# A change to a kernel

A Trainium2 kernel in Tile. Each change is traced through the code before it is run; then its result is given, and at the end why.

## The inputs

From the reference program:

~~~python
D_MODEL = 1024
BATCH = 1
SEQ = 256
DEPTH = 2
N_A_LAYERS = (DEPTH + 1) // 2
N_B_LAYERS = DEPTH - N_A_LAYERS
GDN_HEADS = 8
GDN_HEAD_DIM = 128
GDN_WIDTH = GDN_HEADS * GDN_HEAD_DIM
GDN_CONV = 4
GDN_CHUNK = 64
NSA_HEADS = 16
NSA_GROUPS = 4
NSA_HPG = NSA_HEADS // NSA_GROUPS
NSA_HEAD_DIM = 64
NSA_WIDTH = NSA_HEADS * NSA_HEAD_DIM
CMP_BLOCK = 32
CMP_STRIDE = 16
CMP_HIDDEN = 2 * NSA_HEAD_DIM
SEL_BLOCK = 64
TOP_N = 16
WINDOW = 512
Q_BLOCK = 128
N_BRANCHES = 3
N_KV_PARTS = 2 * N_BRANCHES
REL_BUCKETS = 32
REL_MAX_DIST = 128
MOE_GROUPS = 4
MOE_EXPERTS_PER_GROUP = 4
MOE_EXPERTS = MOE_GROUPS * MOE_EXPERTS_PER_GROUP
MOE_TOP_K = 2
MOE_HIDDEN = 256
DEEPNORM_ALPHA = (2 * DEPTH) ** 0.25
DEEPNORM_BETA = (8 * DEPTH) ** -0.25
LN_EPS = 1e-5
NORM_EPS = 1e-6
NEG_INF = -1e30
HEAD_DIM = 64
A_Q_HEADS = 8
A_KV_HEADS = 2
WINDOW_2 = 128
B_HEADS = 8
WIN_ROWS = 8
WIN_COLS = 16
QCOLS = 16
KCOLS = QCOLS + WIN_COLS
C_Q_HEADS = 8
C_KV_HEADS = 2
A_Q = A_Q_HEADS * HEAD_DIM
def setup_inputs(seed=0):
    out = dict(first_inputs(seed))
    for name, value in second_inputs(seed + 1).items():
        if name != "x":
            out[name + "_2"] = value
    return out
def setup_inputs(seed=0):
    import zlib
    import numpy as np
    out = dict(_drawn_inputs(seed))
    spreads = {}
    factors = {'gdn_norm_w': 8.0,
     'cmp_k_pos': 8.0,
     'cmp_v_pos': 3.503,
     'ln_mix_g': 2.679,
     'ln_ffn_g': 3.301,
     'moe_b_grp': 5.711,
     'moe_b_rt': 8.0,
     'ffn1_norm_2': 4.687,
     'mix_norm_2': 8.0,
     'sink_a_2': 8.0,
     'rpb_b_2': 4.922,
     'qnorm_c_2': 8.0,
     'knorm_c_2': 8.0,
     'ffn2_norm_2': 4.97,
     'final_norm_2': 2.734}
    for name, (base, spread) in spreads.items():
        noise = np.random.default_rng([zlib.crc32(name.encode()), seed]).standard_normal(out[name].shape)
        drawn = base * np.exp(spread * noise) if base else spread * noise
        out[name] = jnp.asarray(drawn.astype(out[name].dtype))
    for name, factor in factors.items():
        out[name] = (out[name] * factor).astype(out[name].dtype)
    return out
~~~

## The kernel

This version passes the check below. Parts that the changes do not touch are left out, as marked.

~~~python
import math
from contextlib import ExitStack
import numpy as np
import concourse.bass as bass
import concourse.tile as tile
from concourse import mybir
F32 = mybir.dt.float32
F32R = mybir.dt.float32r
I32 = mybir.dt.int32
AF = mybir.ActivationFunctionType
OP = mybir.AluOpType
AX = mybir.AxisListType
PSUM = bass.MemoryType.PSUM
D = 1024
KB = 8
T = 256
# ... lines 17 to 20 left out
CAP = 64
# ... lines 22 to 25 left out
_o = 48
for _e in range(1, 17):
    if _e < 16:
        MOE_GU[_e] = _o
        _o += 32
    if _e > 1:
        MOE_DN[_e - 1] = _o
        _o += 16
VEC = {}
for _i, _n in enumerate(["lmg0", "lmb0", "lfg0", "lfb0", "lmg1", "lmb1", "lfg1", "lfb1",
                         "f1n0", "mxn0", "f2n0", "f1n1", "mxn1", "f2n1", "fin"]):
    VEC[_n] = 8 * _i
NVEC = 120
class K:
    def __init__(s, nc, tc, I, ctx):
        s.nc, s.tc, s.I = nc, tc, I
        pool = lambda name, bufs, **k: ctx.enter_context(tc.tile_pool(name=name, bufs=bufs, **k))
        s.cp = pool("const", 1)
        s.ring = pool("ring", 4)
        s.hp = pool("hres", 1)
        s.xp = pool("xsplit", 1)
        s.sp = pool("small", 2)
        s.dp = pool("dram", 1, space=bass.MemoryType.DRAM)
        s.ps = pool("ps", 5, space=PSUM)
        s.pg = pool("pg", 3, space=PSUM)
        s.W = I["W"]
        s.chunk = 0
        s.raws = []
        s.groups = []
        s.stops = [2 * c for c in (MOE_AT[0], MOE_AT[0] + 48, MOE_AT[1], MOE_AT[1] + 48, I["W"].shape[0])]
        s.cur = None
        s.split_by = lambda g: "AV"
        s.ngroup = 0
        s.ahead = 2
        s.clock = 0
        s.queue = []
        s.pump = None
        s.ones = s.cp.tile([128, 128], F32, name="ones")
        nc.gpsimd.memset(s.ones, 1.0)
        s.mhalf = s.cp.tile([128, 3], F32, name="mhalf")
        nc.gpsimd.memset(s.mhalf, -0.5)
    def consts(s):
        s.ident = s.const("ident", [128, 128])
        s.vecs = s.const("vecs", [128, NVEC])
    def const(s, name, shape, pool=None, eng=None):
        t = (pool or s.cp).tile(shape, F32, name="c_" + name)
        (eng or s.nc.scalar).dma_start(t, s.I[name])
        return t
    def table(s, name):
        s.tc.keep_in_program_order(s.nc.scalar.preload_act_table_set(name))
    def bank(s, big=False):
        return (s.pg if big else s.ps).tile([128, 512], F32, name="bankg" if big else "bank")
    def later(s, n, fn):
        s.queue.append((s.clock + n, fn))
    def tick(s):
        s.clock += 1
        due = [q for q in s.queue if q[0] <= s.clock]
        s.queue = [q for q in s.queue if q[0] > s.clock]
        for _, fn in due:
            fn()
        if s.pump is not None:
            s.pump()
    def flush(s):
        while s.queue:
            s.clock += 1
            due = [q for q in s.queue if q[0] <= s.clock]
            s.queue = [q for q in s.queue if q[0] > s.clock]
            for _, fn in due:
                fn()
    @staticmethod
    def pipeline(units, lags):
        for n in range(len(units) + lags[-1]):
            for i, lag in enumerate(lags):
                if 0 <= n - lag < len(units):
                    units[n - lag][i]()
            yield
    def load(s):
        while len(s.raws) < RAW - 1 and s.chunk < 2 * s.W.shape[0]:
            c, half = divmod(s.chunk, 2)
            r = s.ring.tile([128, 1024], F32, name="wraw", bufs=RAW)
            s.nc.sync.dma_start(r, s.W[c][:, half * 1024:(half + 1) * 1024])
            s.chunk += 1
            s.raws.append(r)
    def fill(s):
        nc = s.nc
        s.load()
        while len(s.groups) < s.ahead and s.ngroup < s.stops[0]:
            r = s.raws.pop(0)
            wh = s.ring.tile([128, 1024], F32R, name="wh")
            wl = s.ring.tile([128, 1024], F32R, name="wl")
            by = s.split_by(s.ngroup)
            s.ngroup += 1
            if by[0] == "A":
                nc.scalar.activation(wh, r, AF.Copy)
            else:
                (nc.gpsimd if by[0] == "P" else nc.vector).tensor_copy(wh, r)
            (nc.gpsimd if by[1] == "P" else nc.vector).tensor_sub(wl, r, wh.bitcast(F32))
            s.groups.append((wh, wl))
            s.load()
    def go_on(s, ins=None):
        s.stops.pop(0)
        if ins is None:
            return s.fill()
        with s.tc.issue_after(ins.ins):
            s.fill()
    def nb(s, n=1):
        if s.cur is None or s.cur[1] == 8:
            s.fill()
            s.cur = [s.groups.pop(0), 0]
            s.fill()
        (wh, wl), b = s.cur
        assert b + n <= 8
        s.cur[1] = b + n
        sl = slice(b * 128, (b + n) * 128)
        return wh[:, sl], wl[:, sl]
    def mm3(s, out, w, x, start, stop, **k):
        (wh, wl), (xh, xl) = w, x
        mm = s.nc.tensor.matmul
        mm(out, wh, xh, start=start, stop=False, **k)
        mm(out, wh, xl, start=False, stop=False, **k)
        mm(out, wl, xh, start=False, stop=stop, **k)
    def tile1(s, kbs, x, N, tick=True, mid=False):
        ps = s.bank(True)
        for kb in range(kbs):
            s.mm3(ps[:, :N], s.nb(), x(kb), kb == 0, kb == kbs - 1)
            if mid and kb == kbs // 2 - 1:
                s.tick()
        if tick:
            s.tick()
        return ps[:, :N]
    def linear(s, mts, kbs, x, N):
        for mt in mts:
            yield mt, s.tile1(kbs, x, N)
    def rsqrt(s, x, n, mul, eps, out=None):
        v = s.nc.vector
        P = x.shape[0]
        a = s.sp.tile([128, n], F32, name="rs_a%d" % n)[:P]
        if n <= 3:
            y = s.sp.tile([128, n], F32, name="rs_y%d" % n)[:P]
            v.tensor_scalar(a, x, mul, eps, op0=OP.mult, op1=OP.add)
            s.nc.gpsimd.tensor_tensor(y, a, s.mhalf[:P, :n], op=OP.pow)
            return y
        t = s.sp.tile([128, n], F32, name="rs_t%d" % n)[:P]
        i = s.sp.tile([128, n], I32, name="rs_i%d" % n)[:P]
        y = out if out is not None else s.sp.tile([128, n], F32, name="rs_y%d" % n)[:P]
        v.tensor_scalar(a, x, mul, eps, op0=OP.mult, op1=OP.add)
        v.tensor_scalar(i, a.bitcast(I32), 1, None, op0=OP.arith_shift_right)
        v.tensor_scalar(y.bitcast(I32), i, -1.0, float(0x5f3759df), op0=OP.mult, op1=OP.add)
        for _ in range(3):
            v.tensor_mul(t, y, y)
            v.scalar_tensor_tensor(t, t, -0.5, a, op0=OP.mult, op1=OP.mult)
            v.scalar_tensor_tensor(y, t, 1.5, y, op0=OP.add, op1=OP.mult)
        return y
    def rows(s, out, col, w=128):
        s.nc.tensor.transpose(out, col.to_broadcast([w, 128]), s.ident[:w, :w])
    def split(s, x, h, l, eng=None):
        s.nc.scalar.activation(h, x, AF.Copy)
        s.nc.vector.tensor_sub(l, x, h.bitcast(F32))
    def vec(s, name, kb):
        return s.vecs[:, VEC[name] + kb:VEC[name] + kb + 1]
    def residual_norm(s, tiles_, h, g, b, alpha=ALPHA, meta=None):
        nc = s.nc
        V, A, G, PE = nc.vector, nc.scalar, nc.gpsimd, nc.tensor
        r = h[:, :, :T]
        two = lambda x: x.unsqueeze(1).to_broadcast([128, 2, T])
        pb, pv = s.bank(), s.bank()
        cm = s.np.tile([128, T], F32, name="ln_c", bufs=1)
        a1 = s.np.tile([128, 2, T], F32, name="ln_a1", bufs=1)
        a2 = s.np.tile([128, 2, T], F32, name="ln_a2", bufs=1)
        n = [0]
        def total(m):
            PE.matmul(pb[:, :T], s.ones, r[:, m], start=m == 0, stop=m == 3)
        def sums(x, i, last=False):
            for t in range(2):
                PE.matmul(pv[:, 2 * i + t:2 * i + t + 1], x[:, t * 128:(t + 1) * 128], s.ones[:, 0:1],
                          start=n[0] == 0, stop=last, skip_group_check=True)
                n[0] += 1
        def squares(k, w):
            sq = s.np.tile([128, 2, T], F32, name="ln_sq", tag="ln_sq")[:, :w]
            A.activation(sq, r[:, k:k + w], AF.Square)
            return sq
        def halfway():
            A.activation(cm, pb[:, :T], AF.Copy, scale=2.0 / D)
            for k in (4, 6):
                if alpha == 1.0:
                    (V if k == 4 else G).tensor_sub(r[:, k:k + 2], r[:, k:k + 2], two(cm))
                else:
                    V.scalar_tensor_tensor(r[:, k:k + 2], r[:, k:k + 2], alpha, two(cm), op0=OP.mult, op1=OP.subtract)
            for k in (0, 2):
                V.tensor_sub(r[:, k:k + 2], r[:, k:k + 2], two(cm))
# ... lines 216 to 221 stand in the diff
            ps = ps.rearrange("p (a b) -> p a b", a=w)
            if m < 4:
                V.scalar_tensor_tensor(rm, rm, alpha, ps, op0=OP.mult, op1=OP.add)
                for k in range(m, m + w):
                    s.later(1, lambda k=k: total(k))
                if m + w == 4:
                    s.flush()
                    halfway()
                continue
            V.tensor_add(rm, rm, ps)
            if m + w == 6:
                q = squares(4, 2)
                V.tensor_add(a1, a1, r[:, 4:6])
                V.tensor_add(a1[:, 0], a1[:, 0], a1[:, 1])
                G.tensor_add(a2, a2, q)
                V.tensor_add(a2[:, 0], a2[:, 0], a2[:, 1])
            elif m >= 6:
                q = squares(m, w)
                f1, f2 = r[:, m], q[:, 0]
                if w == 2:
                    f1 = a1[:, 1]
                    V.tensor_add(f1, r[:, 6], r[:, 7])
                    V.tensor_add(f2, f2, q[:, 1])
# ... lines 245 to 270 stand in the diff
        for k in range(0, KB, 2):
            y = s.np.tile([128, 2, T], F32, name="ln_y", tag="ln_sq")
            for sl in ([slice(0, 1), slice(1, 2)] if k == 0 else [slice(0, 2)]):
                w = sl.stop - sl.start
                row = lambda o: pr[:, o:o + T].unsqueeze(1).to_broadcast([128, w, T])
                V.tensor_mul(y[:, sl], r[:, k + sl.start:k + sl.stop], row(0))
                V.tensor_sub(y[:, sl], y[:, sl], row(T))
                for j in range(sl.start, sl.stop):
                    kb = k + j
                    gv, bv = s.vec(g, kb), s.vec(b, kb)
                    if meta is None:
                        A.activation(xh[:, kb, :T], y[:, j], AF.Identity, scale=gv, bias=bv)
                        A.activation(r[:, kb], y[:, j], AF.Identity, scale=gv, bias=bv)
                        V.tensor_sub(xl[:, kb, :T], r[:, kb], xh[:, kb, :T].bitcast(F32))
                    else:
                        (G if j else V).tensor_scalar(h[:, kb, 16:], y[:, j], gv, bv, op0=OP.mult, op1=OP.add)
                        A.copy(h[:, kb, :16], meta[:, kb])
        return h if meta is not None else (h, xh, xl)
    def gdn(s):
        nc, I, tc = s.nc, s.I, s.tc
        V, A, G, PE = nc.vector, nc.scalar, nc.gpsimd, nc.tensor
        f4 = lambda t: t.rearrange("p a b -> p (a b)")
        with ExitStack() as ctx:
            one = ctx.enter_context(tc.tile_pool(name="gdn", bufs=1))
            two = ctx.enter_context(tc.tile_pool(name="gdn2", bufs=2))
            s.table("natural_log_exp_and_others")
            h = s.hp.tile([128, KB, 272], F32, name="h")
            xh = s.xp.tile([128, KB, 272], F32R, name="xh", tag="xh")
            xl = s.xp.tile([128, KB, 272], F32R, name="xl", tag="xl")
            for k in range(0, KB, 2):
                A.dma_start(h[:, k:k + 2, :T], I["xT"][:, k:k + 2])
            s.fill()
            wab = s.const("w_ab", [128, KB, 16], one)
            rowsb = one.tile([128, 16], F32, name="gdn_rows")
            A.dma_start(rowsb, I["gdn_rows"].to_broadcast([128, 16]))
            gmask = s.const("gmask", [128, 4, 128], one)
            conv = s.const("conv", [128, 24, 4], one)
            gneg = s.const("gneg", [128, 128], one)
            gm1 = s.const("gm1", [128, 2, 128], one)
            bdm = s.const("bdm", [128, 8], one)
            normw = s.const("normw", [128, 1], one)
            s.consts()
            for k in range(0, KB, 2):
                s.split(h[:, k:k + 2, :T], xh[:, k:k + 2, :T], xl[:, k:k + 2, :T])
            X = lambda kb: (xh[:, kb, :T], xl[:, kb, :T])
            tile_ = lambda: s.tile1(KB, X, T, mid=True)
            at = lambda n, fn: s.later(n - s.clock, fn)
            c3 = lambda t: t.rearrange("p (t c) -> p t c", t=2)
            tl = lambda n: one.tile([128, 16], F32, name=n)
            ta, e, u, g, beta = tl("g_ta"), tl("g_e"), tl("g_u"), tl("g_g"), tl("g_beta")
            bc = lambda a: a.unsqueeze(1).to_broadcast([128, 2, 8])
            gc, ngc, kd, egc = tl("gc"), tl("ngc"), tl("kd"), tl("egc")
            dtot = one.tile([128, 2, 16], F32, name="dtot")
            E = one.tile([128, 8, 2, 128], F32, name="E", tag="E")
            def decay_in():
                ps = s.bank()
                for t in range(2):
                    for kb in range(KB):
                        PE.matmul(ps[:, t * 16:t * 16 + 16], h[:, kb, t * 128:(t + 1) * 128], wab[:, kb],
                                  start=kb == 0, stop=kb == KB - 1)
                pv = ps[:, :32].rearrange("p (t c) -> p t c", t=2)
                V.tensor_add(c3(ta), pv[:, :, 0:8], bc(rowsb[:, 0:8]))
                ab = tl("g_ab")
                A.activation(ab, ta, AF.Abs)
                A.activation(e, ab, AF.Exp, scale=-1.0)
                A.activation(c3(beta), pv[:, :, 8:16], AF.Exp, scale=-1.0)
                ea = one.tile([128, 8], F32, name="g_ea")
                A.activation(ea, rowsb[:, 8:16], AF.Exp)
                V.tensor_scalar(u, e, 1.0, None, op0=OP.add)
                lnu, d, ru = tl("g_lnu"), tl("g_d"), tl("g_ru")
                A.activation(lnu, u, AF.Ln)
                V.tensor_scalar(d, u, 1.0, None, op0=OP.subtract)
                V.tensor_sub(d, e, d)
                V.reciprocal(ru, u)
                V.tensor_mul(d, d, ru)
                V.tensor_add(lnu, lnu, d)
                V.scalar_tensor_tensor(lnu, ta, 0.0, lnu, op0=OP.max, op1=OP.add)
                V.scalar_tensor_tensor(c3(g), c3(lnu), -1.0, bc(ea), op0=OP.mult, op1=OP.mult)
                V.tensor_scalar(beta, beta, 1.0, None, op0=OP.add)
                V.reciprocal(beta, beta)
            def decays():
# ... lines 352 to 355 left out
                V.tensor_scalar(ngc, pc[:, 0:16], -1.0, None, op0=OP.mult)
# ... lines 357 to 360 left out
            def decay_rows(hh):
                pg = s.bank()
                for j in range(2):
                    for t in range(2):
                        c = t * 8 + hh + j
                        o = (j * 2 + t) * 128
                        s.rows(pg[:, o:o + 128], gc[:, c:c + 1])
                        V.scalar_tensor_tensor(E[:, hh + j, t], pg[:, o:o + 128], ngc[:, c:c + 1], gneg,
                                               op0=OP.add, op1=OP.add)
# ... lines 370 to 381 left out
            def conv_taps(m, ps, c=None):
                c = two.tile([128, T], F32, name="g_conv", bufs=3) if c is None else c
                A.activation(c, ps, AF.Identity, scale=conv[:, m, 3:4])
                for j in range(1, 4):
                    V.scalar_tensor_tensor(c[:, j:], ps[:, :T - j], conv[:, m, 3 - j:4 - j], c[:, j:],
                                           op0=OP.mult, op1=OP.add)
                return c
            silu = lambda out, x: tc.keep_in_program_order(A.activation(out, x, AF.Silu))
            def sumsq(x, dst, hd, when):
                sq = two.tile([128, T], F32, name="g_sq", bufs=3)
                G.tensor_mul(sq, x, x)
# ... lines 393 to 409 left out
            def key_a(hd):
                pb = s.bank()
                for t in range(2):
                    s.rows(pb[:, t * 128:(t + 1) * 128], rkb[:, t * 8 + hd:t * 8 + hd + 1])
                kbs[hd] = two.tile([128, T], F32, name="g_kb", bufs=3)
                V.tensor_mul(kbs[hd], fm[:, hd], pb[:, :T])
            def key_b(hd):
# ... lines 417 to 422 left out
                for t in range(2):
                    c = t * 8 + hd
                    sl = slice(t * 128, (t + 1) * 128)
                    V.scalar_tensor_tensor(kkT[:, hd, t], pk[:, sl], rk[:, c:c + 1], E[:, hd, t],
                                           op0=OP.mult, op1=OP.mult)
# ... lines 428 to 435 left out
            G.memset(Ti, 0.0)
            G.memset(f4(Ti)[:, 0:256:17], 1.0)
            def invert():
# ... lines 439 to 444 left out
                with tc.high_priority(offset=400):
# ... lines 446 to 458 left out
                    for q in range(4):
                        for dst, src, eng in ((Tbd, Tc, V), (Xbd, Xc, G if q % 2 else V)):
# ... lines 461 to 465 left out
            q4 = lambda: two.tile([128, 4, 128], F32, name="g_q4", bufs=10)
            def merge_m(q, lv):
                um = q4()
                G.tensor_mul(um, kk16[:, q * 4:q * 4 + 4], gm1[:, lv].unsqueeze(1).to_broadcast([128, 4, 128]))
# ... lines 470 to 497 left out
            def query_scale():
                s.rsqrt(pssq[:, :16], 16, 1.0, 1e-6, out=rq)
                V.tensor_scalar(rq, rq, 128.0 ** -0.5, None, op0=OP.mult)
            def query_a(hd):
                pb = s.bank()
                for t in range(2):
                    s.rows(pb[:, t * 128:(t + 1) * 128], rq[:, t * 8 + hd:t * 8 + hd + 1])
                    s.rows(pb[:, 256 + t * 128:384 + t * 128], egc[:, t * 8 + hd:t * 8 + hd + 1])
                qn = fm[:, 8 + hd]
                V.tensor_mul(qn, qn, pb[:, :T])
                qe = kbs[hd] = two.tile([128, T], F32, name="g_kb", bufs=3)
                V.tensor_mul(qe, qn, pb[:, T:])
            def query_b(hd):
                pb = s.bank()
                for t in range(2):
# ... lines 513 to 515 left out
                    V.scalar_tensor_tensor(qkT[:, hd, t], pb[:, sl], rk[:, c:c + 1], E[:, hd, t],
                                           op0=OP.mult, op1=OP.mult)
# ... lines 518 to 529 left out
            def scan_v(gr, n):
                t, c = divmod(n, 2)
                pr = slice(c * 64, c * 64 + 64)
# ... lines 533 to 539 left out
                if n:
                    for i in range(4):
                        PE.matmul(pvn[gr][pr, i * 128:(i + 1) * 128], nwT[:, gr * 4 + i, t, pr], St[gr, n][:, i],
                                  start=False, stop=True, skip_group_check=True)
                V.tensor_copy(f4(vn[gr, t][pr]), pvn[gr][pr, :])
            def scan_s(gr, n):
                t, c = divmod(n - 1, 2)
                pr = slice(c * 64, c * 64 + 64)
                pS = s.bank()
                St[gr, n] = q4()
                for i in range(4):
                    PE.matmul(pS[:, i * 128:(i + 1) * 128], kdec[pr, gr * 4 + i, t], vn[gr, t][pr, i], start=True, stop=True)
                if n == 1:
                    V.tensor_copy(f4(St[gr, n]), pS)
                else:
                    for i in range(4):
                        c_ = t * 8 + gr * 4 + i
                        V.scalar_tensor_tensor(St[gr, n][:, i], St[gr, n - 1][:, i], dtot[:, c, c_:c_ + 1],
                                               pS[:, i * 128:(i + 1) * 128], op0=OP.mult, op1=OP.add)
# ... lines 559 to 581 left out
            def out_a(hd):
                pb = s.bank()
                for t in range(2):
                    c_ = t * 4 + hd % 4
                    s.rows(pb[:, t * 128:(t + 1) * 128], ro[hd // 4][:, c_:c_ + 1])
                V.scalar_tensor_tensor(oT[:, hd], oT[:, hd], normw, pb[:, :T], op0=OP.mult, op1=OP.mult)
            def out_b(hd):
                G.tensor_mul(oT[:, hd], oT[:, hd], sz[:, hd])
# ... lines 590 to 646 left out
            s.flush()
            return s.residual_norm(s.linear(range(8), KB, lambda kb: (oh[:, kb, :T], ol[:, kb, :T]), T), h,
                                   "lmg0", "lmb0")
    def moe(s, layer, h, xh, xl):
        nc, I, tc = s.nc, s.I, s.tc
        V, A, G, PE = nc.vector, nc.scalar, nc.gpsimd, nc.tensor
        f2 = lambda t: t.rearrange("p a b -> p (a b)")
        first = MOE_AT[layer]
        meta = s.const("metaT", [128, KB, 16]) if layer == 1 else None
        with ExitStack() as ctx:
            one = ctx.enter_context(tc.tile_pool(name="moe%d" % layer, bufs=1))
            two = ctx.enter_context(tc.tile_pool(name="moe2%d" % layer, bufs=2))
# ... lines 659 to 690 left out
            def route():
# ... lines 692 to 702 left out
                V.scalar_tensor_tensor(p2_, o1, -2.0, p, op0=OP.mult, op1=OP.add)
# ... lines 704 to 723 left out
            def places():
# ... lines 725 to 730 left out
                pv = pp[:, 0:32].rearrange("p (t e) -> p t e", t=2)
                V.scalar_tensor_tensor(posm, pv, 1.0, mask, op0=OP.add, op1=OP.mult)
                V.tensor_scalar(posm, posm, -1.0, None, op0=OP.add)
# ... lines 734 to 741 left out
                V.scalar_tensor_tensor(gover, posm, float(CAP), gate, op0=OP.is_ge, op1=OP.mult)
# ... lines 743 to 748 left out
            def slot_gates_out():
                pv = pgc[:CAP, 2:32].rearrange("p (e b) -> p e b", b=2)
                for b in range(2):
                    V.reduce_sum(gcol[b * CAP:(b + 1) * CAP, 1:16], pv, axis=AX.X)
            XT = one.tile([128, 2, 2, D], F32R, name="m_xt", tag="m_xt")
# ... lines 754 to 760 left out
            def gather(q, kb):
# ... lines 762 to 765 left out
                for part in range(2):
                    for t in range(2):
                        PE.matmul(pg[:, part * w:(part + 1) * w], XT[:, t, part, kb * 128:(kb + 1) * 128],
                                  f2(OH[:, t, 3 * q + 1:3 * q + 4]), start=t == 0, stop=t == 1)
# ... lines 770 to 797 left out
            def gate_rows(gate_, e):
                pgt = s.bank()
                for t in range(2):
                    s.rows(pgt[:, t * 128:(t + 1) * 128], gate_[:, t, e:e + 1])
                return pgt[:, :T].unsqueeze(1).to_broadcast([128, 2, T])
            def dense_hidden(pg, pu, gr=None):
                sg = one.tile([128, 2, T], F32, name="m_sg")
                hh = two.tile([128, 2, T], F32R, name="m_hh", bufs=1)
                hl = two.tile([128, 2, T], F32R, name="m_hl", bufs=1)
                A.activation(f2(sg), pg, AF.Silu)
                if gr is not None:
                    V.tensor_mul(sg, sg, gr)
                V.tensor_mul(f2(sg), f2(sg), pu)
# ... lines 811 to 830 left out
            for m in range(0, 8, 2):
                y = two.tile([128, 2, T], F32, name="m_y0", tag="m_gu")
                V.tensor_mul(y, py0[m // 2].rearrange("p (a b) -> p a b", a=2), gr)
                V.scalar_tensor_tensor(h[:, m:m + 2, :T], h[:, m:m + 2, :T], ALPHA, y, op0=OP.mult, op1=OP.add)
# ... lines 835 to 853 left out
            def selector(e):
                pb = s.bank()
                for t in range(2):
                    s.rows(pb[:, t * 128:(t + 1) * 128], posm[:, t, e:e + 1])
                Sel[e] = two.tile([128, T], F32R, name="m_sel", bufs=8)
                V.tensor_scalar(Sel[e], pb[:, :T], slotp, None, op0=OP.is_equal)
            def hidden(e):
# ... lines 861 to 865 left out
                A.activation(f2(sg), pt[:, :2 * CAP], AF.Silu)
                V.tensor_mul(f2(sg), f2(sg), pt[:, 2 * CAP:4 * CAP])
                s.split(sg, hd[:, :, :CAP], hd[:, :, CAP:])
                HDs[e] = hd
            def down(e):
# ... lines 871 to 878 left out
                for b in range(2):
                    yh = two.tile([128, 512], F32R, name="m_yh%d" % b, bufs=4 + b)
                    yl = two.tile([128, 512], F32R, name="m_yl%d" % b, bufs=4 + b)
                    A.activation(yh, py[b], AF.Copy, scale=gc)
                    V.scalar_tensor_tensor(yl, py[b], gc, yh.bitcast(F32), op0=OP.mult, op1=OP.subtract)
# ... lines 884 to 956 left out
            def last():
# ... lines 958 to 961 left out
            return s.residual_norm(last(), h, "lfg%d" % layer,
                                   "lfb%d" % layer, 1.0, meta)
    def nsa(s, h, xh, xl):
        nc, I = s.nc, s.I
        V, A, G, PE = nc.vector, nc.scalar, nc.gpsimd, nc.tensor
        X = lambda kb: (xh[:, kb, :T], xl[:, kb, :T])
        with ExitStack() as ctx:
            one = ctx.enter_context(s.tc.tile_pool(name="nsa", bufs=1))
            two = ctx.enter_context(s.tc.tile_pool(name="nsa2", bufs=2))
# ... lines 971 to 973 left out
            G.tensor_add(TB[:, :, 0], TB[:, :, 0], caus.unsqueeze(1).to_broadcast([128, 16, 128]))
# ... lines 975 to 977 left out
            for c in range(2):
                G.tensor_add(cb[:, c], cb[:, c], cmask[:, c].unsqueeze(1).to_broadcast([128, 16, 16]))
# ... lines 980 to 988 left out
            for j in range(2):
                G.memset(KP[j][:, 4], 0.0)
# ... lines 991 to 1005 left out
            def hidden(j):
# ... lines 1007 to 1014 left out
                G.memset(hd, 0.0)
                A.activation(hd[:, :, 0:15], pcv[:, 0:4], AF.Silu, bias=hb)
                hid[j] = hd
            def compressed():
# ... lines 1019 to 1023 left out
                for gp in range(2):
                    hr = one.tile([128, 4, 32], F32, name="n_hr%d" % gp)
                    V.tensor_copy(hr, hid[1][:, 2 * gp:2 * gp + 2].rearrange("p a b -> p (a b)").unsqueeze(1).to_broadcast([128, 4, 32]))
                    pv = s.bank()
                    PE.matmul(pv[:, :64], hr.rearrange("p a b -> p (a b)"), w2[:, 1], start=True, stop=True)
                    V.tensor_mul(VB[:, gp], pv[:, :64].unsqueeze(1).to_broadcast([128, 8, 64]),
                                 bdm.unsqueeze(2).to_broadcast([128, 8, 64]))
            sg = one.tile([128, 2, 16, 3], F32, name="n_sg")
            def gates():
# ... lines 1033 to 1039 left out
                V.tensor_scalar(sgf, sgf, 1.0, None, op0=OP.add)
# ... lines 1041 to 1054 left out
            def cmp_softmax(gp):
                pcs = [s.bank() for _ in range(2)]
                for c in range(2):
                    for half in range(2):
                        for j in range(4):
                            pr = slice(half * 64, half * 64 + 64)
                            o = (c * 4 + j) * 16
                            PE.matmul(pcs[half][:, o:o + 16], Q[pr, 4 * gp + j, c * 128:(c + 1) * 128], KC[pr, gp],
# ... lines 1063 to 1078 left out
                V.tensor_scalar(sm[:, 0], sm[:, 0], rv, None, op0=OP.mult)
# ... lines 1080 to 1087 left out
            def unit(j, c):
# ... lines 1089 to 1091 left out
                def scores():
                    P = st["P"] = two.tile([128, 2, 2, 256], F32, name="n_p", bufs=4)
                    mx = two.tile([128, 2, 2], F32, name="n_mx")
                    sm = two.tile([128, 2, 2], F32, name="n_sm")
                    for half in range(2):
                        pr = slice(half * 64, half * 64 + 64)
                        pq = s.bank()
                        rhs = KA[pr, gp] if c else KA[pr, gp, :, 1]
                        PE.matmul(pq[:, :2 * nk], Q[pr, j, c * 128:(c + 1) * 128],
                                  rhs.rearrange("p a b c -> p (a b c)") if c else rhs, start=True, stop=True)
                        tb = TB[:, 2 * j + half].rearrange("p a b -> p (a b)")[:, :nk]
                        for br in range(2):
                            V.tensor_tensor_reduce(P[:, half, br, :nk], pq[:, br * nk:(br + 1) * nk], tb, 1.0, -3e38,
                                                   op0=OP.add, op1=OP.max, accum_out=mx[:, half, br:br + 1])
                        V.tensor_scalar(mx[:, half], mx[:, half], -1.0, None, op0=OP.mult)
# ... lines 1107 to 1111 left out
                    for half in range(2):
                        for br in range(2):
                            p = P[:, half, br, :nk]
                            (G if half and br else V).tensor_scalar(p, p, sm[:, half, br:br + 1], None, op0=OP.mult)
                def turn():
                    P = st["P"]
                    for half in range(2):
# ... lines 1119 to 1123 left out
                        PT = st[half] = two.tile([128, 512], F32, name="n_pt", bufs=4)
                        (A.copy if half else V.tensor_copy)(PT[:, :2 * nk], pt[:, :2 * nk])
                def values():
                    if c == 0:
                        po[j] = s.bank()
                    for half in range(2):
                        pr = slice(half * 64, half * 64 + 64)
                        o = po[j][pr, c * 128:(c + 1) * 128]
# ... lines 1132 to 1166 left out
    def open_second(s, ctx):
        nc, I = s.nc, s.I
        s.p2 = ctx.enter_context(s.tc.tile_pool(name="second", bufs=1))
# ... lines 1170 to 1188 left out
    def rms_tile(s, st, h, kb, g, adder=None):
# ... lines 1190 to 1199 left out
        else:
            sq = s.p2.tile([128, L], F32, name="sq", bufs=4)
# ... lines 1202 to 1205 left out
        else:
            xh, xl = st["xh"], st["xl"]
            nc.scalar.activation(xh[:, kb], h[:, kb], AF.Copy, scale=gv)
            nc.vector.scalar_tensor_tensor(xl[:, kb], h[:, kb], gv, xh[:, kb].bitcast(F32), op0=OP.mult,
# ... lines 1210 to 1215 left out
    def rms_rows(s, st):
        rs = s.rsqrt(st["ss"][:, :3], 3, 1.0 / D, 1e-6)
        pb = s.bank()
        for b, o in enumerate((0, 128, 144)):
            s.rows(pb[:, o:o + 128], rs[:, b:b + 1])
        rb = s.p2.tile([128, L], F32, name="rb", bufs=2)
        s.nc.vector.tensor_copy(rb, pb[:, :L])
        return rb
    def ffn(s, l, k, st, h, nxt):
        nc, I = s.nc, s.I
        V, A, G = nc.vector, nc.scalar, nc.gpsimd
        with ExitStack() as ctx:
            one = ctx.enter_context(s.tc.tile_pool(name="ffn%d%d" % (l, k), bufs=1))
            two = ctx.enter_context(s.tc.tile_pool(name="ffn2%d%d" % (l, k), bufs=3))
# ... lines 1230 to 1234 left out
            for j in range(22):
# ... lines 1236 to 1243 left out
                G.tensor_mul(g, g, u)
                s.split(g, hh[:, j], hl[:, j])
            st = {}
            for m, ps in s.linear(range(8), 22, lambda kb: (hh[:, kb], hl[:, kb]), L):
                V.scalar_tensor_tensor(h[:, m], ps, 0.5, h[:, m], op0=OP.mult, op1=OP.add)
                s.rms_tile(st, h, m, nxt)
        return st
    def mixer(s, l, st, h, bt, nxt):
        nc, I = s.nc, s.I
        V, A, G, PE = nc.vector, nc.scalar, nc.gpsimd, nc.tensor
        with ExitStack() as ctx:
            one = ctx.enter_context(s.tc.tile_pool(name="mx%d" % l, bufs=1))
            two = ctx.enter_context(s.tc.tile_pool(name="mx2%d" % l, bufs=2))
# ... lines 1257 to 1260 left out
            f2 = lambda t: t.rearrange("p a b -> p (a b)")
            NP = 6
            Pb = [one.tile([128, LP], F32, name="x_p%d" % i) for i in range(NP)]
            for p in Pb:
                G.memset(p[:, L:], 0.0)
            pn = [0]
            gain = one.tile([128, 4, L], F32, name="x_gain")
            for i in range(4):
                V.tensor_scalar(gain[:, i], s.ropeC[:, i % 2], s.qkn[:, l, i:i + 1], None, op0=OP.mult)
# ... lines 1270 to 1278 left out
            O = [two.tile([128, 2, 4, L], F32R, name="x_o", bufs=3) for _ in range(3)]
            def to_tokens(ps, dst):
                v = two.tile([128, LP], F32, name="x_v")
                G.memset(v[:, L:], 0.0)
# ... lines 1283 to 1289 left out
            def rope(ps, out, rot, cos, sin, sc=None, sq=None):
                x = two.tile([128, L], F32, name="x_x")
                if sc is None:
                    V.tensor_mul(x, ps, rb)
                else:
                    V.scalar_tensor_tensor(x, ps, sc, rb, op0=OP.mult, op1=OP.mult)
                if sq is not None:
                    G.tensor_mul(sq, x, x)
                def go():
                    pr = s.bank()
                    PE.matmul(pr[:, :L], s.rot[:, rot], x, start=True, stop=True)
                    y = two.tile([128, L], F32, name="x_y")
                    V.tensor_mul(y, pr[:, :L], sin)
                    G.tensor_mul(x, x, cos)
                    G.tensor_add(out, x, y)
                s.later(1, go)
            rqs = {}
            def key_norm(sqk, kraw):
# ... lines 1308 to 1311 left out
                def go():
# ... lines 1313 to 1318 left out
                    V.scalar_tensor_tensor(KC, kraw, 0.125, pb[:, :L], op0=OP.mult, op1=OP.mult)
# ... lines 1320 to 1331 left out
            def soft(rows_, nk, mask, sink, rq):
# ... lines 1333 to 1336 left out
                for i, pq in enumerate(rows_):
# ... lines 1338 to 1340 left out
                    if mask is not None:
                        V.tensor_tensor_reduce(p[:, :nk], pq[:, :nk], mask(i), 1.0, -3e38, op0=OP.add, op1=OP.max,
# ... lines 1343 to 1345 left out
                if sink is not None:
                    V.tensor_tensor(mx, mx, sink, op=OP.max)
                if rq is not None:
                    V.scalar_tensor_tensor(mx, mx, -1.0, rq, op0=OP.mult, op1=OP.mult)
                else:
                    V.tensor_scalar(mx, mx, -1.0, None, op0=OP.mult)
                for i, (p, pq) in enumerate(zip(ps_, rows_)):
                    A.activation(p[:, :nk], p[:, :nk] if mask is not None else pq[:, :nk], AF.Exp,
                                 bias=mx[:, i:i + 1], scale=rq[:, i:i + 1] if rq is not None else 1.0,
                                 accum_out=sm[:, i:i + 1])
                if sink is not None:
# ... lines 1357 to 1360 left out
                for i, p in enumerate(ps_):
                    V.tensor_scalar(p[:, :nk], p[:, :nk], sm[:, i:i + 1], None, op0=OP.mult)
                return ps_
            def turned(p, nk, evac):
                pt = s.bank()
                if nk == L:
                    for b in range(3):
                        PE.transpose(pt[:96, b * 128:(b + 1) * 128], p[:, b * 96:(b + 1) * 96], s.ident)
                    PT = two.tile([96, 3, 128], F32, name="x_pt", bufs=4)
                    evac(f2(PT), pt[:96, :384])
                else:
                    PE.transpose(pt[:16, :128], p[:, :16], s.ident)
                    PT = two.tile([16, 1, 128], F32, name="x_pt16")
                    evac(f2(PT), pt[:16, :128])
                return PT
            po = {}
            def attend(br, q, k, v):
                oh, ol = O[br][:, 0], O[br][:, 1]
                def scores(pq, out, j, hf, tok, nk, **kw):
                    pr = slice(hf * 64, hf * 64 + 64)
                    PE.matmul(pq[out, :nk], q(j)[pr, tok], k(j)[pr, :nk], start=True, stop=True, **kw)
# ... lines 1382 to 1440 left out
            pv = lin()
            rb = s.rms_rows(st)
            rope(pk, KA, 0, s.ropeA[:, 0], s.ropeA[:, 1], sc=0.125)
            to_tokens(pv, VA)
            for j in range(4):
                rope(lin(), QA[:, j], 0, s.ropeA[:, 0], s.ropeA[:, 1])
            for j in range(4):
                V.scalar_tensor_tensor(QKB[:, 1, j], lin(), 0.125, rb, op0=OP.mult, op1=OP.mult)
# ... lines 1449 to 1461 left out
            for br in range(3):
                ob = lambda kb: (O[br][:, 0, kb], O[br][:, 1, kb])
                for m in range(8):
                    t = two.tile([128, L], F32, name="x_t", bufs=2)
# ... lines 1466 to 1468 left out
                    if br == 0:
                        V.scalar_tensor_tensor(merged[:, m], t, 1.0, pu, op0=OP.add, op1=OP.mult)
                    else:
                        V.scalar_tensor_tensor(t, t, 1.0, pu, op0=OP.add, op1=OP.mult)
                        G.tensor_add(merged[:, m], merged[:, m], t)
                    if br == 2:
                        if ml is None:
                            ml = two.tile([128, 2, 4, L], F32R, name="x_ml", tag="x_o", bufs=3).rearrange("p a b t -> p (a b) t")
# ... lines 1477 to 1480 left out
            for m, ps in s.linear(range(8), KB, lambda kb: (mh[:, kb], ml[:, kb]), L):
                V.scalar_tensor_tensor(h[:, m], ps, 0.5, h[:, m], op0=OP.mult, op1=OP.add)
                s.rms_tile(st, h, m, nxt)
        return st
    def second(s, h, out):
        st = {}
# ... lines 1487 to 1493 left out
        s.flush()
# ... lines 1495 to 1541 left out
    same = t[:, None] // 64 == t[None] // 64
# ... lines 1543 to 1638 left out
    st = np.clip(c - 8, 0, 48)
# ... lines 1640 to 1654 left out
def program(nc, tc, I, out):
    with ExitStack() as ctx:
        k = K(nc, tc, I, ctx)
        with tc.tile_pool(name="norm", bufs=2) as k.np:
# ... lines 1659 to 1664 left out
def kernel(**inputs):
# ... lines 1666 to 1675 left out
    return np.ascontiguousarray(o.transpose(2, 1, 0).reshape(1, T, D))
~~~

## The check

Each version is built for the chip and then run in the instruction-level simulator with its race detector on. The run must end, and the outputs must be finite and agree with the reference within bounds. A version can fail by a data race, a semaphore race, a deadlock, NaN or inf, wrong values, a read of memory that it has not written, or a refusal by the build. The simulator fills memory that was never written with NaN and refuses most reads of bytes that still belong to an earlier tile. Tile gives a tile its slot at its first write; tiles of one tag take their slots in the order in which the code first writes them, while other ready work may be reordered; a deadlock over slots is found when the kernel is built. The race detector takes semaphore waits and drains, with what follows from them, as order. Queue order serves between TensorE's matmuls and transposes, except in the row-tile case below; on another engine it does not order a compute instruction's write after an earlier compute instruction's read, whatever the distance. It also counts as data races, when nothing orders them, two engines on one PSUM bank and 32-partition quadrant, reads included; two matmuls from different row tiles of one tiling mode into one bank and quadrant; and two Pool instructions in which different Q7 cores both read or both write the same 16 partitions, the cores being counted from each operand's start partition. A wait on an engine's compute instruction covers its earlier compute instructions. Most reads of SBUF or PSUM bytes last written under another tensor's name are refused, padding included.

## Change 1, to the kernel above

~~~diff
--- before.py
+++ after.py
@@ -216,6 +216,23 @@
             q0, q1 = squares(0, 2), squares(2, 2)
             V.tensor_add(a1, r[:, 0:2], r[:, 2:4])
             G.tensor_add(a2, q0, q1)
+        def stats():
+            s.flush()
+            s.go_on()
+            st = s.np.tile([128, 4, 2], F32, name="ln_st", bufs=1)
+            mu, nv, va, mr = (st[:, i] for i in range(4))
+            V.tensor_scalar(mu, pv[:, 0:2], 1.0 / D, None, op0=OP.mult)
+            V.scalar_tensor_tensor(nv, mu, -1.0, mu, op0=OP.mult, op1=OP.mult)
+            V.tensor_scalar(nv, nv, 1e-5, None, op0=OP.add)
+            V.scalar_tensor_tensor(va, pv[:, 2:4], 1.0 / D, nv, op0=OP.mult, op1=OP.add)
+            rs = s.np.tile([128, 2], F32, name="ln_rs", bufs=1)
+            G.tensor_tensor(rs, va, s.mhalf[:, :2], op=OP.pow)
+            V.tensor_mul(mr, mu, rs)
+            pr = s.bank()
+            for t in range(2):
+                s.rows(pr[:, t * 128:(t + 1) * 128], rs[:, t:t + 1])
+                s.rows(pr[:, T + t * 128:T + (t + 1) * 128], mr[:, t:t + 1])
+            return pr
         for m, ps in tiles_:
             w = ps.shape[1] // T
             rm = r[:, m:m + w]
@@ -245,26 +262,12 @@
                 last = m + w == 8
                 if last:
                     V.tensor_add(a1[:, 0], a1[:, 0], f1)
-                    end = V.tensor_add(a2[:, 0], a2[:, 0], f2)
+                    V.tensor_add(a2[:, 0], a2[:, 0], f2)
                     f1, f2 = a1[:, 0], a2[:, 0]
                 s.later(1, lambda f1=f1: sums(f1, 0, last))
                 s.later(1, lambda f2=f2: sums(f2, 1, last))
-                if last:
-                    s.go_on(end)
-        s.flush()
-        st = s.np.tile([128, 4, 2], F32, name="ln_st", bufs=1)
-        mu, nv, va, mr = (st[:, i] for i in range(4))
-        V.tensor_scalar(mu, pv[:, 0:2], 1.0 / D, None, op0=OP.mult)
-        V.scalar_tensor_tensor(nv, mu, -1.0, mu, op0=OP.mult, op1=OP.mult)
-        V.tensor_scalar(nv, nv, 1e-5, None, op0=OP.add)
-        V.scalar_tensor_tensor(va, pv[:, 2:4], 1.0 / D, nv, op0=OP.mult, op1=OP.add)
-        rs = s.np.tile([128, 2], F32, name="ln_rs", bufs=1)
-        G.tensor_tensor(rs, va, s.mhalf[:, :2], op=OP.pow)
-        V.tensor_mul(mr, mu, rs)
-        pr = s.bank()
-        for t in range(2):
-            s.rows(pr[:, t * 128:(t + 1) * 128], rs[:, t:t + 1])
-            s.rows(pr[:, T + t * 128:T + (t + 1) * 128], mr[:, t:t + 1])
+        with s.tc.block():
+            pr = stats()
         if meta is None:
             xh = s.xp.tile([128, KB, 272], F32R, name="xh", tag="xh")
             xl = s.xp.tile([128, KB, 272], F32R, name="xl", tag="xl")
~~~

### Trace

1. The diff, hunk by hunk.
- Hunk 1 adds `stats()` inside `residual_norm`. It calls `s.flush()`, then `s.go_on()` with no instruction, then the statistics chain. The chain reads `pv` (pool `ps`, tag `bank`, 5 slots), writes `ln_st` [128,4,2] and `ln_rs` [128,2] in `s.np`, and takes `pr = s.bank()`.
- Hunk 2 drops the name `end` and removes `if last: s.go_on(end)` from the loop. It removes the inline `s.flush()` and chain, and puts `with s.tc.block(): pr = stats()` in their place.

2. Is the chain the same text? Line by line, the instructions from `st = s.np.tile(...)` to the four `s.rows` calls match the removed ones in operands, constants and engines. `pv[:, 0:2]` holds the sums and `pv[:, 2:4]` the sums of squares. The `rows` calls write `pr` columns 0:128 and 256:384 for t=0, and 128:256 and 384:512 for t=1, all inside the 512 columns. No operand, tile or shape is new, so space does not grow.

3. Does `pv` get all its matmuls before `mu` reads it? With w=1 the trips run as follows.
- m=0..3 queue `total(k)`; at m=3 come `s.flush()` and `halfway()`.
- m=5 folds `r[:, 4:6]` into `a1` and `a2`.
- m=6 queues `sums(r[:,6],0)` and `sums(q[:,0],1)`, with `last` bound late.
- The generator's tick for m=7 fires those two while `last` is still False.
- m=7 sets `last=True` and queues the final two `sums`.
`stats()` is called right after the loop and `s.flush()` is its first line. The final four matmuls are therefore traced before `V.tensor_scalar(mu, pv[:, 0:2], ...)`. `start=n[0] == 0` still marks only the first matmul into that bank.

4. Does `go_on` still run once per norm? Before, it ran when `m + w == 8`, once per call. Now it runs once in `stats()`. `s.stops` has five entries. The printed calls of `residual_norm` are in `gdn` and `moe`, the latter once per layer; any call in `nsa` is left out. The number of pops per call is unchanged, so `s.stops[0]` stays valid.

5. Does the later pop change which weights are consumed? The pop now follows `s.flush()` instead of preceding it. A queued function that called `s.nb()` would see the old stop. At that point the queue holds the two `sums` closures, which use `s.ones` and no weights. `flush` does not call `s.pump`. Anything queued earlier with a longer delay would come from left-out lines; `gdn` itself calls `s.flush()` just before the norm. On the printed lines the order of the groups is the same.

6. What goes with `s.go_on(end)`? The removed piece is `with s.tc.issue_after(ins.ins)`. It added ordering edges without semaphores from the VectorE instructions of `fill` to `end`. Those instructions are `tensor_sub(wl, r, wh.bitcast(F32))` and, depending on `split_by`, the `wh` copy. They read a `wraw` tile and write fresh `wh` and `wl` tiles, and touch neither `a1`, `a2`, `pv` nor `h`. The edge thus carried placement on the queue and no data dependency. The waits of `wh` on the `wraw` DMA and of `wl` on `wh` come from Tile's dependency tracking and remain.

7. Can the freed splits deadlock on ring slots? `wh` and `wl` have 4 slots each. At a stop, `s.groups` is empty and `s.cur` holds the last group g. `fill` then creates g+1 and g+2, since `s.ahead` is 2 in the printed constructor.
- Group g+1 takes the slot of g-3 and g+2 the slot of g-2.
- Those are released by matmuls (in the `gdn` norm by `mm3` in `tile1`), all traced earlier.
- If a split is placed early on VectorE, ahead of `V.tensor_add(rm, rm, ps)`, it waits for matmuls of g-3 or g-2.
- Those matmuls need a `bankg` slot (3 slots), which in the `gdn` norm an earlier `V.scalar_tensor_tensor(rm, rm, alpha, ps, ...)` frees.
Tile assigns the slot at the first write during scheduling, so the split is placed only once that release is scheduled. Every other `s.fill()` in `nb` runs in this same state with no such edge. The release of g-2 depends on nothing that the split produces, so no cycle forms.

8. The `wraw` ring. `load` keeps at most `RAW - 1` raws pending, and each `pop(0)` is followed by `s.load()`. The new DMA takes the slot of a raw whose two readers were already traced: the `wh` copy and the `wl` subtraction of the group just split or an earlier one. These readers depend on the slots of step 7 only. `RAW` is defined in left-out lines.

9. PSUM slots inside the block. `pb` and `pv` are created at entry and `pr` in `stats()`, at most three of five `bank` slots.
- `pb` is last read in `halfway()`.
- `pv` is read by `mu` and `va`, both on VectorE, after the final `sums` matmul.
- `pr` is written by four transposes and read after the block by `V.tensor_mul(y..., row(0))`.
The Trainium skill, "PSUM — Partial Sum Buffer", states that two engines on one bank and quadrant collide, reads included. Here no TensorE write to `pv` is traced after the first VectorE read, and all four writes to `pr` precede its first read. Banks held by the caller across the norm are the same as before.

10. What does `with s.tc.block()` do? Its definition is not printed, and the Trainium skill does not say. The question is whether a strict grouping of its contents could close a cycle. The block holds the final `sums` matmuls, the weight splits with their `load` DMAs, and the chain.
- Its inputs `a1[:, 0]`, `a2[:, 0]`, the earlier `pv` matmuls, `s.ones`, `s.mhalf` and `s.ident` are all written before it.
- The slots it needs are released by instructions before it or inside it: `wh`/`wl` per step 7, `wraw` per step 8, and `ln_st`/`ln_rs` by the previous norm's readers.
- The tiles that leave it (`pr`, `wh`, `wl`, `wraw`) are read only by later code.
Nothing inside waits on anything traced after it, so even a schedule as one discrete unit can complete.

11. Neighbours on GpSimd. `G.tensor_tensor(rs, va, s.mhalf[:, :2], op=OP.pow)` may now sit next to a split when `split_by` returns "P". Both start at partition 0 and span 128 partitions, so each Q7 core keeps its own 16 partitions, and the tiles are disjoint.

12. Weighing. The arithmetic is identical, the flush still precedes the read of `pv`, and the removed edge carried no data. The riskiest access is the unanchored write of `wh` and `wl` in `fill`. It is closed by `while len(s.groups) < s.ahead`, which keeps the live groups under the 4 slots. What remains open is the unprinted behaviour of `tc.block()`, which could refuse the build or mishandle a tile crossing its edge. No printed line shows either. The forecast is a pass.

Verdict before the run: it passes the check (chance of passing: 72 in 100).

### Result

The version deadlocked.

~~~text
DeadlockException: Deadlock detected!
Tile wraw_2587 (needed by I-2578, BassTileConditionalBlock from kernel.py::269) is waiting for a slot of tag 'wraw' (without tag= or offset=, a tile's tag is its name) of pool 'ring' (bufs=6); only 5 of that tag's slots are held (by wraw_2340, wraw_2373, wraw_2406, wraw_2451, wraw_2483), but this control-flow block can't start until as many are free as its body uses.
If the tiles on a line above must be live at the same time, raise bufs= for their tag or give some of them another tag.
  line 1675, in kernel: with tile.TileContext(nc) as tc:
~~~

## Trying a fix

The message says that the block cannot start: its body needs tile `wraw_2587`, five of the six slots of tag `wraw` are held, and as many must be free as the body uses. At the stop `s.raws` holds `RAW - 1`, five, tiles. `fill`, called by `s.go_on()` inside the block, makes two groups at the printed `s.ahead = 2`: two `s.raws.pop(0)`, each followed by a `load`. The body thus uses two `wraw` slots where one is free. The split readers that would release a second slot sit in that same body. Steps 8 and 10 counted such releases inside the block as available. The line at fault is `s.go_on()` within `stats()`. A repair must take the refill out of the block; moving `s.flush()` with it keeps the change's order, flush before pop, without the `issue_after` edge.

~~~diff
--- before.py
+++ after.py
@@ -218,6 +218,4 @@
             G.tensor_add(a2, q0, q1)
         def stats():
-            s.flush()
-            s.go_on()
             st = s.np.tile([128, 4, 2], F32, name="ln_st", bufs=1)
             mu, nv, va, mr = (st[:, i] for i in range(4))
@@ -267,4 +265,6 @@
                 s.later(1, lambda f1=f1: sums(f1, 0, last))
                 s.later(1, lambda f2=f2: sums(f2, 1, last))
+        s.flush()
+        s.go_on()
         with s.tc.block():
             pr = stats()
~~~

The block now first writes only `ln_st`, `ln_rs` and `pr`, one slot each, while `pb` and `pv` take at most two of the five `bank` slots. The `wraw` loads outside it can take slots one at a time as the splits release them. The final `sums` matmuls still precede the read of `pv`. The remaining risk is `pr`, first written inside the block and read after it, or banks held by unprinted caller lines; a pass is more likely. Chance of passing: 83 in 100.

The patched version passed the check.

The run confirms that the block can start once the refill stands before it, and that `pr` may be written inside the block and read after it; the patched version was not run on a chip. The patch cures the fault for the check. It gives up having the final `sums` matmuls and the refill in the block. Moving `s.flush()` was not tested apart from `s.go_on()`, so its need is unproven. The sentence "A repair must take the refill out of the block" is too strong: the message also offers a larger `bufs=` for the tag, which was not run.

## Why change 1 failed

The deciding rule comes from the message: this control-flow block can't start until as many slots of tag `wraw` are free as its body uses, so here a release inside the body comes too late. In the kernel before the change the same `fill` ran outside any block. Each load then waited only for its own slot, which a split traced earlier would free.

On a chip. The build stops while the instructions are being ordered, so no program exists and nothing reaches a chip.

The trace in hindsight. Step 10 went wrong in its conclusion: "Nothing inside waits on anything traced after it, so even a schedule as one discrete unit can complete". It treated a release inside the block as available to an allocation inside the block. Under its own assumption of a discrete unit, it should have compared the free slots at entry with the slots the body uses. Step 10 also says that `wh` is read only by later code, but the `tensor_sub` inside the block reads it; that does not bear on the fault.

The printed `while len(s.raws) < RAW - 1` against `bufs=RAW` leaves at most one `wraw` slot free when the pending list is full, whatever `RAW` is. Step 8 had that limit and the load after each pop, and step 7 had `s.ahead`, but neither counted the loads against the free slots. In this block the argument of step 8 does not hold for a load whose slot waits for a split in the same block.

Step 7 was also wrong to say that every other `s.fill()` in `nb` runs in the same state: on the printed lines those calls run outside any block, and away from a stop they refill one group at a time where the block makes two. Step 12 named the writes of `wh` and `wl` as riskiest, while the shortage was in the loads beside them. The entry rule itself was not printed before the run, but the shortfall of two against one could be counted. The two rests on `s.ahead` as the constructor sets it, which a left-out line could change; the message itself shows only that the body uses more than the one free slot.

To carry over. When code that creates pool tiles is moved into a control-flow block such as `tc.block()`, count for each tag the slots free at entry against the slots the body uses, including those for tiles made by helpers such as a prefetch refill. In this block, the slots that were held at entry by tiles whose last readers are in the body did not count as free.
